# A change to a kernel

A Trainium2 kernel in raw Bass. Each change is traced through the code before it is run; then its result is given, and at the end why.

## The inputs

From the reference program:

~~~python
D_MODEL = 1024
BATCH = 1
SEQ = 512
DEPTH = 1
CHUNK = 64
EPS = 1e-6
D_MIX = D_MODEL
ATT_HEADS = 8
ATT_KV_HEADS = 2
ATT_HEAD_DIM = 64
ATT_REP = ATT_HEADS // ATT_KV_HEADS
WINDOW = 128
WIN_CHUNKS = WINDOW // CHUNK
ATT_WIDTH = ATT_HEADS * ATT_HEAD_DIM
KV_WIDTH = ATT_KV_HEADS * ATT_HEAD_DIM
SGU_WIDTH = D_MIX - ATT_WIDTH
SGU_GROUPS = 4
SGU_GROUP_DIM = SGU_WIDTH // SGU_GROUPS
SGU_LEN = 128
IN_WIDTH = ATT_WIDTH + 2 * KV_WIDTH + 2 * SGU_WIDTH
PEER_HEADS = 8
N_KEYS = 128
N_EXPERTS = N_KEYS * N_KEYS
PEER_TOPK = 16
D_KEY = 256
D_HALF = D_KEY // 2
PEER_TOKEN_BLOCK = 128
kernel_name = "hybrid_swa_sink_gmlp_peer_block"
_drawn_inputs = setup_inputs
def setup_inputs(seed: int = 0) -> dict:
    key = jax.random.key(seed)
    ks = jax.random.split(key, 20)
    D = D_MODEL
    nrm = lambda k, shape, s: jax.random.normal(k, shape, jnp.float32) * s
    gain = lambda k: 1.0 + nrm(k, (DEPTH, D), 0.05)
    return {
        "x": nrm(ks[0], (BATCH, SEQ, D), 1.0),
        "c": nrm(ks[1], (BATCH, D), 1.0),
        "w_ada": nrm(ks[2], (DEPTH, D, 6 * D), 0.5 * D ** -0.5),
        "b_ada": nrm(ks[3], (DEPTH, 6 * D), 0.01),
        "g_pre_mix": gain(ks[4]),
        "g_post_mix": gain(ks[5]),
        "g_pre_ffn": gain(ks[6]),
        "g_post_ffn": gain(ks[7]),
        "w_in": nrm(ks[8], (DEPTH, D, IN_WIDTH), D ** -0.5),
        "attn_sinks": nrm(ks[9], (DEPTH, ATT_HEADS), 1.0),
        "sgu_norm": 1.0 + nrm(ks[10], (DEPTH, SGU_WIDTH), 0.05),
        "sgu_w": nrm(ks[11], (DEPTH, SGU_GROUPS, SGU_LEN, SGU_LEN), SGU_LEN ** -0.5),
        "sgu_b": 1.0 + nrm(ks[12], (DEPTH, SGU_GROUPS, SGU_LEN), 0.1),
        "w_out": nrm(ks[13], (DEPTH, D_MIX, D), D_MIX ** -0.5),
        "peer_query": nrm(ks[14], (DEPTH, D, PEER_HEADS * D_KEY), D ** -0.5),
        "peer_keys": nrm(ks[15], (DEPTH, PEER_HEADS, 2, N_KEYS, D_HALF), D_HALF ** -0.5),
        "peer_down": nrm(ks[16], (DEPTH, N_EXPERTS, D), D ** -0.5),
        "peer_up": nrm(ks[17], (DEPTH, N_EXPERTS, D), D ** -0.5),
    }
def setup_inputs(seed=0):
    import zlib
    import numpy as np
    out = dict(_drawn_inputs(seed))
    spreads = {}
    factors = {'g_post_ffn': 4.136, 'attn_sinks': 4.288}
    for name, (base, spread) in spreads.items():
        noise = np.random.default_rng([zlib.crc32(name.encode()), seed]).standard_normal(out[name].shape)
        drawn = base * np.exp(spread * noise) if base else spread * noise
        out[name] = __import__('jax').numpy.asarray(drawn.astype(out[name].dtype))
    for name, factor in factors.items():
        out[name] = (out[name] * factor).astype(out[name].dtype)
    return out
~~~

## The kernel

This version passes the check below. Parts that the changes do not touch are left out, as marked.

~~~python
from contextlib import ExitStack
import concourse.bass as bass
from concourse import mybir
F32 = mybir.dt.float32
F32R = mybir.dt.float32r
U32 = mybir.dt.uint32
ALU = mybir.AluOpType
ACT = mybir.ActivationFunctionType
AXX = mybir.AxisListType.X
P = 128
D = 1024
T = 512
KT = D // P
NB = T // P
HEADS, KV_HEADS, HD = 8, 2, 64
CHUNK = 64
ATT = HEADS * HD
KVW = KV_HEADS * HD
SGU = D - ATT
GROUPS = SGU // P
IN_W = ATT + 2 * KVW + 2 * SGU
K_AT, V_AT = ATT, ATT + KVW
U_AT, SV_AT = ATT + 2 * KVW, ATT + 2 * KVW + SGU
PH = 8
TOPK = 16
KEYS = 128
TILES = KEYS
EPS = 1e-6
LOWEST = -3.0e38
ADA_COLUMN_A = [2, 3, 0, 1]
ADA_ROW_1 = [4, 5]
ADA_COLUMN_B = [8, 9, 6, 7]
ADA_ROW_2 = [10, 11]
ADA_ORDER = ADA_COLUMN_A + ADA_ROW_1 + ADA_COLUMN_B + ADA_ROW_2
ADA_SLOTS = 3
SH1, SC1, SH2, SC2 = 0, 8, 24, 32
ROW_C, ROW_B, ROW_G1, ROW_G2, ROWS = 0, 8, 56, 64, 72
Z_SV, Z_U, Z_K, Z_Q, Z_V, Z_VS, Z_JOBS = 0, 4, 8, 9, 13, 14, 15
Z_BANKS = [5, 6, 7, 1, 2, 3, 4]
HEAD_STEPS = 3 * 20 + 5
TB = 8
GROUP = 2
class Chain:
    def __init__(self, eng, sem):
        self.eng, self.sem, self.base, self.n = eng, sem, 0, 0
    def mark(self, ins):
        ins.then_inc(self.sem, 1)
        self.n += 1
    def wait(self):
        self.eng.wait_ge(self.sem, self.base + self.n)
    def link(self, ins):
        self.mark(ins)
        self.wait()
    def enter(self, turn, per_turn):
        self.before, self.per_turn = self.base + self.n, per_turn
        self.base, self.n = turn * per_turn + self.before, 0
    def leave(self, turns):
        assert self.n == self.per_turn, self.n
        self.base, self.n = self.before + turns * self.per_turn, 0
class Region:
    def __init__(self, nc, start, limit):
        self.nc, self.at, self.limit = nc, start, limit
# ... lines 63 to 70 left out
def build_block(nc, x, c, w_ada, b_ada, g_pre_mix, g_post_mix, g_pre_ffn, g_post_ffn, w_in, attn_sinks,
                sgu_norm, sgu_w, sgu_b, w_out, peer_query, peer_keys, peer_down, peer_up, out):
    ctx = ExitStack()
    with ctx:
        def sem(name):
            return ctx.enter_context(nc.semaphore(name))
        base, limit = -(-nc.sbuf_base // 32) * 32, nc.sbuf_usable_end
        kept = Region(nc, base, limit)
        ident = kept("ident", [P])
# ... lines 80 to 86 left out
        svsum = kept("svsum", [NB])
        x1 = kept("x1", [NB, D])
        gg2 = kept("gg2", [D])
        h2_at = kept.at
        h2hi = kept("h2hi", [KT, T], F32R)
        h2lo = kept("h2lo", [KT, T], F32R)
        rest_at = kept.at
# ... lines 94 to 102 left out
        HTW = CHUNK + T
# ... lines 104 to 112 left out
        wT = r("wT", [GROUPS, P])
        c_col = r("c_col", [KT])
        c_bc = r("c_bc", [KT, P])
        sgub = r("sgub", [GROUPS, P])
        sgun = r("sgun", [SGU])
        sinks = r("sinks", [HEADS])
        amax = r("amax", [HEADS])
        asum = r("asum", [HEADS])
        asink = r("asink", [HEADS])
        rows = r("rows", [P])
        sgw = r("sgw", [GROUPS, P])
        ajunk = sgw[:].rearrange("p g i -> p (g i)")
        r = Region(nc, hT_at, w_in_at)
        s_sb = [r(f"s_sb{i}", [HEADS, P]) for i in range(2)]
        pT = [r(f"pT{i}", [HEADS, P]) for i in range(2)]
        r = Region(nc, w_in_at, ada_at)
# ... lines 129 to 131 left out
        xn2 = r("xn2", [NB, D])
# ... lines 133 to 139 left out
        htmp = [r(f"htmp{i}", [T]) for i in range(2)]
# ... lines 141 to 152 left out
        best = r("best", [NB, PH, TOPK])
        bsum = r("bsum", [NB, PH])
        pick = r("pick", [3, NB, PH, TOPK])
        r = Region(nc, rest_at, w_in_at)
        pickT = r("pickT", [3, T])
        onehot2 = [r(f"onehot2_{i}", [TB, KEYS]) for i in range(2)]
        gated1 = [r(f"gated1_{i}", [TB, KEYS]) for i in range(2)]
        r = Region(nc, r.at, limit)
        stage = [r(f"stage{i}", [KEYS, P]) for i in range(2)]
        r = Region(nc, rest_at, limit)
        y = r("y", [NB, D])
        down = [r(f"down{i}", [D]) for i in range(2)]
        up = [r(f"up{i}", [D]) for i in range(2)]
        gate = [r(f"gate{i}", [T]) for i in range(2)]
        dhi = [r(f"dhi{i}", [KT, P], F32R) for i in range(2)]
        dlo = [r(f"dlo{i}", [KT, P], F32R) for i in range(2)]
        uhi = [[r(f"uhi{g}{i}", [D], F32R) for i in range(GROUP)] for g in range(2)]
        ulo = [[r(f"ulo{g}{i}", [D], F32R) for i in range(GROUP)] for g in range(2)]
        gel = [r(f"gel{i}", [T]) for i in range(2)]
        acts = [r(f"acts{i}", [T]) for i in range(2)]
        ahi = [[r(f"ahi{g}{i}", [T], F32R) for i in range(GROUP)] for g in range(2)]
        alo = [[r(f"alo{g}{i}", [T], F32R) for i in range(GROUP)] for g in range(2)]
        junk = r("junk", [D])
        bank = [ctx.enter_context(nc.psum_tensor(f"bank{i}", [P, 512], F32)) for i in range(8)]
        gates_dram = nc.dram_tensor("gates_dram", [TILES, KEYS, T], F32).ap()
        x_v = x[0].rearrange("(b p) d -> b p d", p=P)
        out_v = out[0].rearrange("(b p) d -> b p d", p=P)
        ada_v = w_ada[0].rearrange("(k p) n -> p k n", p=P)
# ... lines 181 to 186 left out
        def row(ap):
            return ap.broadcast_to([P] + list(ap.shape[1:]))
        def one(view, n):
            return view[bass.ds(n, 1)].rearrange("o p m -> (o p) m")
# ... lines 191 to 195 left out
        stored = [sem(f"stored{i}") for i in range(2)]
        down_in = [sem(f"down_in{i}") for i in range(2)]
        up_in = [sem(f"up_in{i}") for i in range(2)]
        gate_in = [sem(f"gate_in{i}") for i in range(2)]
        out_done = sem("out_done")
        ident_ok, zeros_ok = sem("ident_ok"), sem("zeros_ok")
        pe_rows, pe_wT, ada_used, pe_h1, pe_z = (sem(n) for n in ("pe_rows", "pe_wT", "ada_used", "pe_h1", "pe_z"))
        pe_s, pe_pt, pe_o, pe_sgu, pe_mix = (sem(n) for n in ("pe_s", "pe_pt", "pe_o", "pe_sgu", "pe_mix"))
        pe_keys, pe_h2, pe_q, pe_sc, pe_pick = (sem(n) for n in ("pe_keys", "pe_h2", "pe_q", "pe_sc", "pe_pick"))
        pe_g, pe_t, pe_d, pe_u = (sem(n) for n in ("pe_g", "pe_t", "pe_d", "pe_u"))
        act_silu, act_ss, act_root, act_h1, act_z, act_sv = (
            sem(n) for n in ("act_silu", "act_ss", "act_root", "act_h1", "act_z", "act_sv"))
        act_s, act_exp, act_pt, act_o = (sem(n) for n in ("act_s", "act_exp", "act_pt", "act_o"))
        act_keys, act_h2, act_wq, act_q, act_sc, act_gexp, act_pick, act_g = (
            sem(n) for n in ("act_keys", "act_h2", "act_wq", "act_q", "act_sc", "act_gexp", "act_pick", "act_g"))
        act_dhi, act_uhi, act_gelu, act_ahi = (sem(n) for n in ("act_dhi", "act_uhi", "act_gelu", "act_ahi"))
        dve = sem("dve")
        dve_c, dve_ms, dve_xn1, dve_mod, dve_h1, dve_wT = (
            sem(n) for n in ("dve_c", "dve_ms", "dve_xn1", "dve_mod", "dve_h1", "dve_wT"))
        dve_center, dve_vn, dve_sgu, dve_sub, dve_p, dve_gg = (
            sem(n) for n in ("dve_center", "dve_vn", "dve_sgu", "dve_sub", "dve_p", "dve_gg"))
        dve_mix, dve_x1, dve_xn2, dve_htmp, dve_h2 = (
            sem(n) for n in ("dve_mix", "dve_x1", "dve_xn2", "dve_htmp", "dve_h2"))
        dve_top, dve_pair, dve_sel, dve_bsub, dve_pick, dve_hot = (
            sem(n) for n in ("dve_top", "dve_pair", "dve_sel", "dve_bsub", "dve_pick", "dve_hot"))
        dve_dlo, dve_act, dve_alo, dve_y = (sem(n) for n in ("dve_dlo", "dve_act", "dve_alo", "dve_y"))
        pool_wq, pool_hit, pool_ulo, pool = (sem(n) for n in ("pool_wq", "pool_hit", "pool_ulo", "pool"))
        block = ctx.enter_context(nc.Block())
        @block.sync
        def _(sp):
# ... lines 226 to 257 left out
            def load_wq(h, s):
                sp.dma_start(wq[s][:], wq_v[:, :, bass.ds(h * 256 + s * P, P)]).then_inc(wq_in[s], 16)
# ... lines 260 to 263 left out
                    sp.wait_ge(act_wq, 2 * h - 1 + s)
                    sp.wait_ge(pool_wq, 2 * h - 1 + s)
                    load_wq(h, s)
            for b in range(NB):
                sp.wait_ge(act_g, (b + 1) * (P // 4))
                sp.dma_start(gates_dram[:, :, b * P:(b + 1) * P].rearrange("i p t -> p i t"),
                             stage[b % 2][:]).then_inc(stored[b % 2], 16)
            for s in range(2):
                sp.wait_ge(stored[s], 16 * NB // 2)
            def load_tile(n, s):
                sp.dma_start(down[s][:], one(down_v, n)).then_inc(down_in[s], 16)
                sp.dma_start(up[s][:], one(up_v, n)).then_inc(up_in[s], 16)
                sp.dma_start(gate[s][:], one(gates_dram, n)).then_inc(gate_in[s], 16)
# ... lines 277 to 292 left out
        def _(gp):
            gp.memset(ident[:], 0.0).then_inc(pool, 1)
            gp.iota(iota[:], pattern=[[1, P]], base=0, channel_multiplier=0,
                    allow_small_or_imprecise_dtypes=True).then_inc(ident_ok, 1)
            gp.wait_ge(pool, 1)
            gp.affine_select(out=ident[:], in_=ident[:], compare_op=ALU.not_equal, fill=1.0, base=0,
                             pattern=[[-1, P]], channel_multiplier=1).then_inc(ident_ok, 1)
            gp.wait_ge(ident_ok, 2)
            gp.memset(hT[:, :, 0:CHUNK], 0.0).then_inc(zeros_ok, 1)
            gp.wait_ge(zeros_ok, 1)
            gp.memset(kT[:, 0:CHUNK], 0.0).then_inc(zeros_ok, 1)
            gp.wait_ge(zeros_ok, 2)
            gp.memset(wT[CHUNK:P, :, 0:CHUNK], 0.0).then_inc(zeros_ok, 1)
            def split_wq(h):
                for s in range(2):
                    gp.wait_ge(act_wq, 2 * h + s + 1)
                    gp.tensor_tensor(wqlo[s][:], wq[s][:], wqhi[s][:].bitcast(F32), ALU.subtract).then_inc(pool_wq, 1)
            def weigh_hits(h):
                gp.wait_ge(dve_pair, 2 * h + 2)
                for s in range(2):
                    gp.tensor_tensor(hit[s][:], hit[s][:],
                                     topf[:, s].unsqueeze(2).broadcast_to([P, NB, TOPK, TOPK]),
                                     ALU.mult).then_inc(pool_hit, 1)
            split_wq(0)
            with gp.Fori(1, PH) as h:
                split_wq(h)
                weigh_hits(h - 1)
            weigh_hits(PH - 1)
            gp.wait_ge(stored[0], 16 * NB // 2)
            gp.wait_ge(stored[1], 16 * NB // 2)
            def split_up(i, g):
                for s in range(2):
                    n = 2 * i + s
                    gp.wait_ge(act_uhi, n + 1)
                    gp.tensor_tensor(ulo[g][s][:], up[s][:], uhi[g][s][:].bitcast(F32), ALU.subtract).then_inc(pool_ulo, 1)
            with gp.Fori(0, TILES // (2 * GROUP)) as i:
                for g in range(2):
                    split_up(2 * i + g, g)
        @block.scalar
        def _(act):
            act.dma_start(sgw[:], sgu_w[0].rearrange("g i j -> i g j")).then_inc(misc_in, 16)
# ... lines 334 to 419 left out
            for j in range(KT):
                act.wait_ge(dve_htmp, j + 1)
                act.activation(h2hi[:, j, :], htmp[j % 2][:], ACT.Copy).then_inc(act_h2, 1)
            def head(h, first=False):
                for s in range(2):
                    act.wait_ge(wq_in[s], 16 * h + 16)
                    if not first:
                        act.wait_ge(pe_q, 2 * h)
                    act.activation(wqhi[s][:], wq[s][:], ACT.Copy).then_inc(act_wq, 1)
                for s in range(2):
                    act.wait_ge(pe_q, 2 * h + s + 1)
                    if not first:
                        act.wait_ge(pe_sc, 2 * h)
                    act.activation(pqT[s][:], bank[1 + s][:], ACT.Copy).then_inc(act_q, 1)
                for s in range(2):
                    act.wait_ge(pe_sc, 2 * h + s + 1)
                    if not first:
                        act.wait_ge(dve_top, h)
                    act.activation(score[s][:].rearrange("p b k -> p (b k)"), bank[3 + s][:],
                                   ACT.Copy).then_inc(act_sc, 1)
# ... lines 440 to 444 left out
                           pick[:, 2].rearrange("p b h k -> p (b h k)"), ACT.Exp).then_inc(act_gexp, 1)
            for k in range(3):
                act.wait_ge(pe_pick, k + 1)
                act.activation(pickT[:, k, :], bank[5 + k][:], ACT.Copy).then_inc(act_pick, 1)
            for b in range(NB):
                if b >= 2:
                    act.wait_ge(stored[b % 2], 16)
                with act.Fori(0, P // (2 * TB)) as i:
# ... lines 453 to 457 left out
                                bank[1 + 2 * u + s][:].rearrange("p (t i) -> p t i", t=4),
                                ACT.Copy).then_inc(act_g, 1)
            for s in range(2):
                act.wait_ge(stored[s], 16 * NB // 2)
            def down_hi(n, s):
                for k in range(2):
                    act.wait_ge(pe_t, 2 * n + k + 1)
                    act.activation(dhi[s][:, 4 * k:4 * k + 4, :].rearrange("p k e -> p (k e)"), bank[k][:],
                                   ACT.Copy).then_inc(act_dhi, 1)
            def tile(i, g, s, first=False, second=False, last=False):
                n = 2 * i + s
                if not last:
                    down_hi(n + 1, 1 - s)
                if not first and not second:
                    act.wait_ge(pe_u, 8 * (i - 1))
                act.wait_ge(up_in[s], 16 * i + 16)
                act.activation(uhi[g][s][:], up[s][:], ACT.Copy).then_inc(act_uhi, 1)
                act.wait_ge(pe_d, n + 1)
                if not first:
                    act.wait_ge(dve_act, n - 1)
                act.activation(gel[s][:], bank[2 + s][:], ACT.Gelu).then_inc(act_gelu, 1)
                act.wait_ge(dve_act, n + 1)
                act.activation(ahi[g][s][:], acts[s][:], ACT.Copy).then_inc(act_ahi, 1)
            down_hi(0, 0)
            for g in range(2):
                for s in range(2):
                    tile(g, g, s, first=g == 0, second=g == 1)
            with act.Fori(1, TILES // 4 - 1) as i:
                for g in range(2):
                    for s in range(2):
                        tile(2 * i + g, g, s)
            for g in range(2):
                for s in range(2):
                    tile(TILES // 2 - 2 + g, g, s, last=g == 1 and s == 1)
            for b in range(NB):
                act.wait_ge(dve_y, 8 * (TILES // 2))
                act.activation(junk[:], y[:, b, :], ACT.Square, accum_out=ssq[:, 24 + b:25 + b]).then_inc(act_ss, 1)
                act.wait_ge(act_ss, NB + 3 * NB + b + 1)
            act.wait_ge(dve_ms, 3 + 2 * NB)
            act.activation(root[:, 16:20], ssq[:, 24:28], ACT.Sqrt).then_inc(act_root, 1)
        @block.vector
        def _(ve):
            ch = Chain(ve, dve)
            def mean_square(dst, src, width):
                return ve.tensor_scalar(dst, src, 1.0 / width, EPS, ALU.mult, ALU.add)
# ... lines 503 to 615 left out
            for j in range(KT + 1):
                if j < KT:
                    ve.wait_ge(pe_h2, j + 1)
                    if j >= 2:
                        ve.wait_ge(dve_h2, j - 1)
                    ve.tensor_scalar(htmp[j % 2][:], bank[1 + j % 4][:], scale2[:, j:j + 1],
                                     modc[:, SH2 + j:SH2 + j + 1], ALU.mult, ALU.add).then_inc(dve_htmp, 1)
                if j >= 1:
                    ve.wait_ge(act_h2, j)
# ... lines 625 to 687 left out
            ch.link(ve.reciprocal(bsum[:], bsum[:]))
            ve.tensor_tensor(pick[:, 2], best[:], bsum[:].unsqueeze(3).broadcast_to([P, NB, PH, TOPK]),
                             ALU.mult).then_inc(dve_pick, 1)
            ve.wait_ge(act_pick, 3)
            def hot_rows(m, u):
                tokens = bass.ds(m * TB, TB)
                ve.tensor_tensor(onehot2[u][:], iota[:].unsqueeze(1).broadcast_to([P, TB, KEYS]),
                                 pickT[:, 1, tokens].unsqueeze(2).broadcast_to([P, TB, KEYS]), ALU.is_equal).then_inc(dve_hot, 1)
                for k in range(TB):
                    ve.tensor_scalar(gated1[u][:, k, :], iota[:], pickT[:, 0, bass.ds(m * TB + k, 1)],
                                     pickT[:, 2, bass.ds(m * TB + k, 1)], ALU.is_equal, ALU.mult).then_inc(dve_hot, 1)
            for u in range(2):
                hot_rows(u, u)
            with ve.Fori(1, T // (2 * TB)) as i:
                for u in range(2):
                    ve.wait_ge(pe_g, 4 * i + 2 * u - 2)
                    hot_rows(2 * i + u, u)
            for s in range(2):
                ve.wait_ge(stored[s], 16 * NB // 2)
            ch.link(ve.memset(y[:], 0.0))
            def down_lo(n, s):
                if n is not None:
                    ve.wait_ge(pe_d, n - 1)
                for k in range(2):
                    ve.wait_ge(act_dhi, 2 * (0 if n is None else n) + k + 1)
                    part = slice(4 * k, 4 * k + 4)
                    ve.tensor_tensor(dlo[s][:, part, :].rearrange("p k e -> p (k e)"), bank[k][:],
                                     dhi[s][:, part, :].rearrange("p k e -> p (k e)").bitcast(F32),
                                     ALU.subtract).then_inc(dve_dlo, 1)
            def add_y(i, q):
                ve.wait_ge(pe_u, 8 * i + q + 1)
                part = y[:, q // 2, (q % 2) * 512:(q % 2) * 512 + 512]
                ve.tensor_tensor(part, part, bank[4 + q % 4][:], ALU.add).then_inc(dve_y, 1)
            def tile(i, g, s, first=False, last=False):
                n = 2 * i + s
                if not last:
                    down_lo(n + 1, 1 - s)
                if not first:
                    for q in range(4 * s, 4 * s + 4):
                        add_y(i - 1, q)
                ve.wait_ge(act_gelu, n + 1)
                ve.wait_ge(gate_in[s], 16 * i + 16)
                if not first:
                    ve.wait_ge(dve_alo, n - 1)
                ve.tensor_tensor(acts[s][:], gel[s][:], gate[s][:], ALU.mult).then_inc(dve_act, 1)
                ve.wait_ge(act_ahi, n + 1)
                ve.tensor_tensor(alo[g][s][:], acts[s][:], ahi[g][s][:].bitcast(F32), ALU.subtract).then_inc(dve_alo, 1)
            down_lo(None, 0)
            for g in range(2):
                for s in range(2):
                    tile(g, g, s, first=g == 0)
            with ve.Fori(1, TILES // 4 - 1) as i:
                for g in range(2):
                    for s in range(2):
                        tile(2 * i + g, g, s)
            for g in range(2):
                for s in range(2):
                    tile(TILES // 2 - 2 + g, g, s, last=g == 1 and s == 1)
            for q in range(8):
                add_y(TILES // 2 - 1, q)
            ve.wait_ge(act_ss, NB + 3 * NB + NB)
            mean_square(ssq[:, 24:28], ssq[:, 24:28], D).then_inc(dve_ms, 1)
            ve.wait_ge(act_root, 2 + 2 * NB + 1)
# ... lines 751 to 757 left out
        def _(pe):
# ... lines 759 to 900 left out
                    last = pe.transpose(bank[5 + m % 2][:, k * P:(k + 1) * P], keys[:, 4 * m + k, :], ident[:])
                last.then_inc(pe_keys, 1)
            pe.wait_ge(dve_xn2, NB)
            for j in range(KT):
                if j >= 4:
                    pe.wait_ge(dve_htmp, j - 3)
                for b in range(NB):
                    last = pe.transpose(bank[1 + j % 4][:, b * P:(b + 1) * P], xn2[:, b, j * P:(j + 1) * P], ident[:])
                last.then_inc(pe_h2, 1)
            pe.wait_ge(act_h2, KT)
            pe.wait_ge(dve_h2, KT)
            pe.wait_ge(act_keys, 4)
            def head(h, first=False):
                for s in range(2):
                    pe.wait_ge(act_wq, 2 * h + s + 1)
                    pe.wait_ge(pool_wq, 2 * h + s + 1)
                    for k in range(KT):
                        pe.matmul(bank[1 + s][:], wqhi[s][:, k, :], h2hi[:, k, :], start=k == 0, stop=False)
                        pe.matmul(bank[1 + s][:], wqhi[s][:, k, :], h2lo[:, k, :], start=False, stop=False)
                        last = pe.matmul(bank[1 + s][:], wqlo[s][:, k, :], h2hi[:, k, :], start=False, stop=k == KT - 1)
                    last.then_inc(pe_q, 1)
                for s in range(2):
                    pe.wait_ge(act_q, 2 * h + s + 1)
                    if not first:
                        pe.wait_ge(act_sc, 2 * h)
                    for b in range(NB):
                        last = pe.matmul(bank[3 + s][:, b * P:(b + 1) * P], pqT[s][:, b * P:(b + 1) * P],
                                         keysT[:, bass.ds(2 * h + s, 1), :].rearrange("p o k -> p (o k)"),
                                         start=True, stop=True)
                    last.then_inc(pe_sc, 1)
# ... lines 931 to 933 left out
            pe.wait_ge(dve_pick, 1)
            pe.wait_ge(dve_sel, 2 * PH)
            for k in range(3):
                for b in range(NB):
                    last = pe.transpose(bank[5 + k][:, b * P:(b + 1) * P], pick[:, k, b].rearrange("p h k -> p (h k)"), ident[:])
                last.then_inc(pe_pick, 1)
            def gate_products(m, u, first=False):
                pe.wait_ge(dve_hot, 9 * m + 9)
                for s in range(2):
                    if not first:
                        pe.wait_ge(act_g, 2 * m + s - 3)
                    for k in range(4):
                        last = pe.matmul(bank[1 + 2 * u + s][:, k * P:(k + 1) * P], onehot2[u][:, 4 * s + k, :],
                                         gated1[u][:, 4 * s + k, :], start=True, stop=True)
                    last.then_inc(pe_g, 1)
            for u in range(2):
                gate_products(u, u, first=True)
            with pe.Fori(1, T // (2 * TB)) as i:
                for u in range(2):
                    gate_products(2 * i + u, u)
            def transpose_down(n, s, first=False):
                pe.wait_ge(down_in[s], 8 * (n - s) + 16)
                for k in range(2):
                    if not first:
                        pe.wait_ge(dve_dlo, 2 * n + k - 1)
                    for q in range(4):
                        at = (4 * k + q) * P
                        last = pe.transpose(bank[k][:, q * P:(q + 1) * P], down[s][:, at:at + P], ident[:])
                    last.then_inc(pe_t, 1)
            def multiply_down(n, s, first=False):
                pe.wait_ge(dve_dlo, 2 * n + 2)
                if not first:
                    pe.wait_ge(act_gelu, n - 1)
                for k in range(KT):
                    pe.matmul(bank[2 + s][:], dhi[s][:, k, :], h2hi[:, k, :], start=k == 0, stop=False)
                    pe.matmul(bank[2 + s][:], dhi[s][:, k, :], h2lo[:, k, :], start=False, stop=False)
                    last = pe.matmul(bank[2 + s][:], dlo[s][:, k, :], h2hi[:, k, :], start=False, stop=k == KT - 1)
                last.then_inc(pe_d, 1)
            def multiply_up(i, g, q, first=False):
                if q < 4 and not first:
                    pe.wait_ge(dve_y, 8 * i + q - 3)
                elif q >= 4:
                    pe.wait_ge(dve_y, 8 * i + q - 3)
                rows_, half = slice((q // 2) * P, (q // 2 + 1) * P), slice((q % 2) * 512, (q % 2) * 512 + 512)
                for s in range(GROUP):
                    pe.matmul(bank[4 + q % 4][:], ahi[g][s][:, rows_], uhi[g][s][:, half], start=s == 0, stop=False)
                    pe.matmul(bank[4 + q % 4][:], ahi[g][s][:, rows_], ulo[g][s][:, half], start=False, stop=False)
                    last = pe.matmul(bank[4 + q % 4][:], alo[g][s][:, rows_], uhi[g][s][:, half],
                                     start=False, stop=s == GROUP - 1)
                last.then_inc(pe_u, 1)
            def group_ready(i):
                pe.wait_ge(dve_alo, 2 * i + 2)
                pe.wait_ge(pool_ulo, 2 * i + 2)
            def tile(i, g, s, first=False, second=False, last=False):
                n = 2 * i + s
                if not last:
                    transpose_down(n + 1, 1 - s)
                multiply_down(n, s, first=first)
                if not first:
                    if s == 0:
                        group_ready(i - 1)
                    for q in range(4 * s, 4 * s + 4):
                        multiply_up(i - 1, 1 - g, q, first=second)
            transpose_down(0, 0, first=True)
            for g in range(2):
# ... lines 999 to 1005 left out
                for s in range(2):
                    tile(TILES // 2 - 2 + g, g, s, last=g == 1 and s == 1)
            group_ready(TILES // 2 - 1)
            for q in range(8):
                multiply_up(TILES // 2 - 1, 1, q)
_INS = ["x", "c", "w_ada", "b_ada", "g_pre_mix", "g_post_mix", "g_pre_ffn", "g_post_ffn", "w_in", "attn_sinks",
        "sgu_norm", "sgu_w", "sgu_b", "w_out", "peer_query", "peer_keys", "peer_down", "peer_up"]
def kernel(**inputs):
# ... lines 1014 to 1018 left out
    args = [nc.dram_tensor(n, a.shape, mybir.dt.from_np(a.dtype), kind="ExternalInput").ap() for n, a in arrays.items()]
    result = nc.dram_tensor("out_x", arrays["in_x"].shape, F32, kind="ExternalOutput").ap()
# ... lines 1021 to 1024 left out
~~~

## The check

Each version is built for the chip and then run in the instruction-level simulator with its race detector on. The run must end, and the outputs must be finite and agree with the reference within bounds. A version can fail by a data race, a semaphore race, a deadlock, NaN or inf, wrong values, a read of memory that it has not written, or a refusal by the build. The simulator fills memory that was never written with NaN and refuses most reads of bytes that still belong to an earlier tile.

## Change 1, to the kernel above

~~~diff
--- before.py
+++ after.py
@@ -39,6 +39,10 @@
 Z_BANKS = [5, 6, 7, 1, 2, 3, 4]
 HEAD_STEPS = 3 * 20 + 5
 TB = 8
+GB = NB - 1
+TD = GB * P
+PICKS = PH * TOPK
+OUTS = 2 * GB
 GROUP = 2
 class Chain:
     def __init__(self, eng, sem):
@@ -87,6 +91,11 @@
         svsum = kept("svsum", [NB])
         x1 = kept("x1", [NB, D])
         gg2 = kept("gg2", [D])
+        h2nat_at = kept.at
+        h2nat = kept("h2nat", [D])
+        ids_at = kept.at
+        ids = kept("ids", [PICKS], U32)
+        gate3 = kept("gate3", [PICKS])
         h2_at = kept.at
         h2hi = kept("h2hi", [KT, T], F32R)
         h2lo = kept("h2lo", [KT, T], F32R)
@@ -113,8 +122,6 @@
         wT = r("wT", [GROUPS, P])
         c_col = r("c_col", [KT])
         c_bc = r("c_bc", [KT, P])
-        sgub = r("sgub", [GROUPS, P])
-        sgun = r("sgun", [SGU])
         sinks = r("sinks", [HEADS])
         amax = r("amax", [HEADS])
         asum = r("asum", [HEADS])
@@ -122,6 +129,9 @@
         rows = r("rows", [P])
         sgw = r("sgw", [GROUPS, P])
         ajunk = sgw[:].rearrange("p g i -> p (g i)")
+        r = Region(nc, h2nat_at, ids_at)
+        sgub = r("sgub", [GROUPS, P])
+        sgun = r("sgun", [SGU])
         r = Region(nc, hT_at, w_in_at)
         s_sb = [r(f"s_sb{i}", [HEADS, P]) for i in range(2)]
         pT = [r(f"pT{i}", [HEADS, P]) for i in range(2)]
@@ -154,7 +164,7 @@
         bsum = r("bsum", [NB, PH])
         pick = r("pick", [3, NB, PH, TOPK])
         r = Region(nc, rest_at, w_in_at)
-        pickT = r("pickT", [3, T])
+        pickT = r("pickT", [3, TD])
         onehot2 = [r(f"onehot2_{i}", [TB, KEYS]) for i in range(2)]
         gated1 = [r(f"gated1_{i}", [TB, KEYS]) for i in range(2)]
         r = Region(nc, r.at, limit)
@@ -163,18 +173,25 @@
         y = r("y", [NB, D])
         down = [r(f"down{i}", [D]) for i in range(2)]
         up = [r(f"up{i}", [D]) for i in range(2)]
-        gate = [r(f"gate{i}", [T]) for i in range(2)]
+        gate = [r(f"gate{i}", [TD]) for i in range(2)]
         dhi = [r(f"dhi{i}", [KT, P], F32R) for i in range(2)]
         dlo = [r(f"dlo{i}", [KT, P], F32R) for i in range(2)]
         uhi = [[r(f"uhi{g}{i}", [D], F32R) for i in range(GROUP)] for g in range(2)]
         ulo = [[r(f"ulo{g}{i}", [D], F32R) for i in range(GROUP)] for g in range(2)]
-        gel = [r(f"gel{i}", [T]) for i in range(2)]
-        acts = [r(f"acts{i}", [T]) for i in range(2)]
-        ahi = [[r(f"ahi{g}{i}", [T], F32R) for i in range(GROUP)] for g in range(2)]
-        alo = [[r(f"alo{g}{i}", [T], F32R) for i in range(GROUP)] for g in range(2)]
+        gel = [r(f"gel{i}", [TD]) for i in range(2)]
+        acts = [r(f"acts{i}", [TD]) for i in range(2)]
+        ahi = [[r(f"ahi{g}{i}", [TD], F32R) for i in range(GROUP)] for g in range(2)]
+        alo = [[r(f"alo{g}{i}", [TD], F32R) for i in range(GROUP)] for g in range(2)]
         junk = r("junk", [D])
+        rows_d = [r(f"rows_d{i}", [D]) for i in range(4)]
+        rows_u = [r(f"rows_u{i}", [D]) for i in range(4)]
+        idx_d = [r(f"idx_d{i}", [1], U32) for i in range(4)]
+        idx_u = [r(f"idx_u{i}", [1], U32) for i in range(4)]
+        dots = r("dots", [4])
+        gel3 = r("gel3", [4])
+        coef = r("coef", [4])
         bank = [ctx.enter_context(nc.psum_tensor(f"bank{i}", [P, 512], F32)) for i in range(8)]
-        gates_dram = nc.dram_tensor("gates_dram", [TILES, KEYS, T], F32).ap()
+        gates_dram = nc.dram_tensor("gates_dram", [TILES, KEYS, TD], F32).ap()
         x_v = x[0].rearrange("(b p) d -> b p d", p=P)
         out_v = out[0].rearrange("(b p) d -> b p d", p=P)
         ada_v = w_ada[0].rearrange("(k p) n -> p k n", p=P)
@@ -197,18 +214,21 @@
         down_in = [sem(f"down_in{i}") for i in range(2)]
         up_in = [sem(f"up_in{i}") for i in range(2)]
         gate_in = [sem(f"gate_in{i}") for i in range(2)]
+        rows_d_in = [sem(f"rows_d_in{i}") for i in range(4)]
+        rows_u_in = [sem(f"rows_u_in{i}") for i in range(4)]
         out_done = sem("out_done")
         ident_ok, zeros_ok = sem("ident_ok"), sem("zeros_ok")
         pe_rows, pe_wT, ada_used, pe_h1, pe_z = (sem(n) for n in ("pe_rows", "pe_wT", "ada_used", "pe_h1", "pe_z"))
         pe_s, pe_pt, pe_o, pe_sgu, pe_mix = (sem(n) for n in ("pe_s", "pe_pt", "pe_o", "pe_sgu", "pe_mix"))
         pe_keys, pe_h2, pe_q, pe_sc, pe_pick = (sem(n) for n in ("pe_keys", "pe_h2", "pe_q", "pe_sc", "pe_pick"))
-        pe_g, pe_t, pe_d, pe_u = (sem(n) for n in ("pe_g", "pe_t", "pe_d", "pe_u"))
+        pe_g, pe_t, pe_d, pe_u, pe_hn = (sem(n) for n in ("pe_g", "pe_t", "pe_d", "pe_u", "pe_hn"))
         act_silu, act_ss, act_root, act_h1, act_z, act_sv = (
             sem(n) for n in ("act_silu", "act_ss", "act_root", "act_h1", "act_z", "act_sv"))
         act_s, act_exp, act_pt, act_o = (sem(n) for n in ("act_s", "act_exp", "act_pt", "act_o"))
         act_keys, act_h2, act_wq, act_q, act_sc, act_gexp, act_pick, act_g = (
             sem(n) for n in ("act_keys", "act_h2", "act_wq", "act_q", "act_sc", "act_gexp", "act_pick", "act_g"))
-        act_dhi, act_uhi, act_gelu, act_ahi = (sem(n) for n in ("act_dhi", "act_uhi", "act_gelu", "act_ahi"))
+        act_dhi, act_uhi, act_gelu, act_ahi, act_hn, act_g3 = (
+            sem(n) for n in ("act_dhi", "act_uhi", "act_gelu", "act_ahi", "act_hn", "act_g3"))
         dve = sem("dve")
         dve_c, dve_ms, dve_xn1, dve_mod, dve_h1, dve_wT = (
             sem(n) for n in ("dve_c", "dve_ms", "dve_xn1", "dve_mod", "dve_h1", "dve_wT"))
@@ -219,7 +239,10 @@
         dve_top, dve_pair, dve_sel, dve_bsub, dve_pick, dve_hot = (
             sem(n) for n in ("dve_top", "dve_pair", "dve_sel", "dve_bsub", "dve_pick", "dve_hot"))
         dve_dlo, dve_act, dve_alo, dve_y = (sem(n) for n in ("dve_dlo", "dve_act", "dve_alo", "dve_y"))
-        pool_wq, pool_hit, pool_ulo, pool = (sem(n) for n in ("pool_wq", "pool_hit", "pool_ulo", "pool"))
+        dve_ids, dve_dot, dve_coef, dve_add = (sem(n) for n in ("dve_ids", "dve_dot", "dve_coef", "dve_add"))
+        pool_wq, pool_hit, pool_ulo, pool_idx, pool = (
+            sem(n) for n in ("pool_wq", "pool_hit", "pool_ulo", "pool_idx", "pool"))
+        STORED = [16 * len(range(s, GB, 2)) for s in range(2)]
         block = ctx.enter_context(nc.Block())
         @block.sync
         def _(sp):
@@ -264,12 +287,12 @@
                     sp.wait_ge(act_wq, 2 * h - 1 + s)
                     sp.wait_ge(pool_wq, 2 * h - 1 + s)
                     load_wq(h, s)
-            for b in range(NB):
+            for b in range(GB):
                 sp.wait_ge(act_g, (b + 1) * (P // 4))
                 sp.dma_start(gates_dram[:, :, b * P:(b + 1) * P].rearrange("i p t -> p i t"),
                              stage[b % 2][:]).then_inc(stored[b % 2], 16)
             for s in range(2):
-                sp.wait_ge(stored[s], 16 * NB // 2)
+                sp.wait_ge(stored[s], STORED[s])
             def load_tile(n, s):
                 sp.dma_start(down[s][:], one(down_v, n)).then_inc(down_in[s], 16)
                 sp.dma_start(up[s][:], one(up_v, n)).then_inc(up_in[s], 16)
@@ -318,16 +341,36 @@
                 split_wq(h)
                 weigh_hits(h - 1)
             weigh_hits(PH - 1)
-            gp.wait_ge(stored[0], 16 * NB // 2)
-            gp.wait_ge(stored[1], 16 * NB // 2)
-            def split_up(i, g):
-                for s in range(2):
-                    n = 2 * i + s
+            gp.wait_ge(stored[0], STORED[0])
+            gp.wait_ge(stored[1], STORED[1])
+            gp.wait_ge(dve_ids, 1)
+            ch = Chain(gp, pool_idx)
+            def gather(rows_, table, idx, n, k):
+                ch.link(gp.tensor_copy(idx[k][:], ids[:, bass.ds(n, 1)]))
+                gp.nop(nofuse=True)
+                return gp.indirect_dma_start(rows_[k][:], None, table[0], bass.IndirectOffsetOnAxis(ap=idx[k][:, 0:1], axis=0))
+            def gather_up(n, k, first=False):
+                if not first:
+                    gp.wait_ge(dve_add, n - 3)
+                gather(rows_u, peer_up, idx_u, n, k).then_inc(rows_u_in[k], 16)
+            def turn(i, first=False, second=False):
+                for k in range(4):
+                    n = 4 * i + k
+                    if not first:
+                        gather_up(n - 4, k, first=second)
+                        gp.wait_ge(dve_dot, n - 3)
+                    gather(rows_d, peer_down, idx_d, n, k).then_inc(rows_d_in[k], 16)
                     gp.wait_ge(act_uhi, n + 1)
+                    g, s = k // 2, k % 2
                     gp.tensor_tensor(ulo[g][s][:], up[s][:], uhi[g][s][:].bitcast(F32), ALU.subtract).then_inc(pool_ulo, 1)
-            with gp.Fori(0, TILES // (2 * GROUP)) as i:
-                for g in range(2):
-                    split_up(2 * i + g, g)
+            turn(0, first=True)
+            turn(1, second=True)
+            with gp.Fori(2, PICKS // 4) as i:
+                ch.enter(i - 2, 8)
+                turn(i)
+                ch.leave(PICKS // 4 - 2)
+            for k in range(4):
+                gather_up(PICKS - 4 + k, k)
         @block.scalar
         def _(act):
             act.dma_start(sgw[:], sgu_w[0].rearrange("g i j -> i g j")).then_inc(misc_in, 16)
@@ -420,6 +463,9 @@
             for j in range(KT):
                 act.wait_ge(dve_htmp, j + 1)
                 act.activation(h2hi[:, j, :], htmp[j % 2][:], ACT.Copy).then_inc(act_h2, 1)
+            for s in range(2):
+                act.wait_ge(pe_hn, 4 * s + 4)
+                act.activation(h2nat[:, s * 512:s * 512 + 512], bank[7 * s][:], ACT.Copy).then_inc(act_hn, 1)
             def head(h, first=False):
                 for s in range(2):
                     act.wait_ge(wq_in[s], 16 * h + 16)
@@ -445,8 +491,8 @@
                            pick[:, 2].rearrange("p b h k -> p (b h k)"), ACT.Exp).then_inc(act_gexp, 1)
             for k in range(3):
                 act.wait_ge(pe_pick, k + 1)
-                act.activation(pickT[:, k, :], bank[5 + k][:], ACT.Copy).then_inc(act_pick, 1)
-            for b in range(NB):
+                act.activation(pickT[:, k, :], bank[5 + k][:, 0:TD], ACT.Copy).then_inc(act_pick, 1)
+            for b in range(GB):
                 if b >= 2:
                     act.wait_ge(stored[b % 2], 16)
                 with act.Fori(0, P // (2 * TB)) as i:
@@ -458,7 +504,7 @@
                                 bank[1 + 2 * u + s][:].rearrange("p (t i) -> p t i", t=4),
                                 ACT.Copy).then_inc(act_g, 1)
             for s in range(2):
-                act.wait_ge(stored[s], 16 * NB // 2)
+                act.wait_ge(stored[s], STORED[s])
             def down_hi(n, s):
                 for k in range(2):
                     act.wait_ge(pe_t, 2 * n + k + 1)
@@ -469,15 +515,18 @@
                 if not last:
                     down_hi(n + 1, 1 - s)
                 if not first and not second:
-                    act.wait_ge(pe_u, 8 * (i - 1))
+                    act.wait_ge(pe_u, OUTS * (i - 1))
                 act.wait_ge(up_in[s], 16 * i + 16)
                 act.activation(uhi[g][s][:], up[s][:], ACT.Copy).then_inc(act_uhi, 1)
                 act.wait_ge(pe_d, n + 1)
                 if not first:
                     act.wait_ge(dve_act, n - 1)
-                act.activation(gel[s][:], bank[2 + s][:], ACT.Gelu).then_inc(act_gelu, 1)
+                act.activation(gel[s][:], bank[2 + s][:, 0:TD], ACT.Gelu).then_inc(act_gelu, 1)
                 act.wait_ge(dve_act, n + 1)
                 act.activation(ahi[g][s][:], acts[s][:], ACT.Copy).then_inc(act_ahi, 1)
+            def gelu_dots(i):
+                act.wait_ge(dve_dot, 4 * i)
+                act.activation(gel3[:], dots[:], ACT.Gelu).then_inc(act_g3, 1)
             down_hi(0, 0)
             for g in range(2):
                 for s in range(2):
@@ -486,11 +535,16 @@
                 for g in range(2):
                     for s in range(2):
                         tile(2 * i + g, g, s)
+                        if g == 0 and s == 0:
+                            gelu_dots(i)
             for g in range(2):
                 for s in range(2):
                     tile(TILES // 2 - 2 + g, g, s, last=g == 1 and s == 1)
+                    if g == 0 and s == 0:
+                        gelu_dots(TILES // 4 - 1)
+            gelu_dots(TILES // 4)
             for b in range(NB):
-                act.wait_ge(dve_y, 8 * (TILES // 2))
+                act.wait_ge(dve_y, OUTS * (TILES // 2)) if b < GB else act.wait_ge(dve_add, PICKS)
                 act.activation(junk[:], y[:, b, :], ACT.Square, accum_out=ssq[:, 24 + b:25 + b]).then_inc(act_ss, 1)
                 act.wait_ge(act_ss, NB + 3 * NB + b + 1)
             act.wait_ge(dve_ms, 3 + 2 * NB)
@@ -618,6 +672,7 @@
                     ve.wait_ge(pe_h2, j + 1)
                     if j >= 2:
                         ve.wait_ge(dve_h2, j - 1)
+                        ve.wait_ge(pe_hn, j - 1)
                     ve.tensor_scalar(htmp[j % 2][:], bank[1 + j % 4][:], scale2[:, j:j + 1],
                                      modc[:, SH2 + j:SH2 + j + 1], ALU.mult, ALU.add).then_inc(dve_htmp, 1)
                 if j >= 1:
@@ -688,6 +743,13 @@
             ch.link(ve.reciprocal(bsum[:], bsum[:]))
             ve.tensor_tensor(pick[:, 2], best[:], bsum[:].unsqueeze(3).broadcast_to([P, NB, PH, TOPK]),
                              ALU.mult).then_inc(dve_pick, 1)
+            ve.wait_ge(dve_pick, 1)
+            number = best[:, GB].rearrange("p h k -> p (h k)")
+            ch.mark(ve.tensor_copy(gate3[:], pick[:, 2, GB].rearrange("p h k -> p (h k)")))
+            ch.link(ve.scalar_tensor_tensor(out=number, in0=pick[:, 0, GB].rearrange("p h k -> p (h k)"),
+                                            scalar=float(KEYS), in1=pick[:, 1, GB].rearrange("p h k -> p (h k)"),
+                                            op0=ALU.mult, op1=ALU.add))
+            ve.tensor_copy(ids[:], number).then_inc(dve_ids, 1)
             ve.wait_ge(act_pick, 3)
             def hot_rows(m, u):
                 tokens = bass.ds(m * TB, TB)
@@ -698,12 +760,12 @@
                                      pickT[:, 2, bass.ds(m * TB + k, 1)], ALU.is_equal, ALU.mult).then_inc(dve_hot, 1)
             for u in range(2):
                 hot_rows(u, u)
-            with ve.Fori(1, T // (2 * TB)) as i:
+            with ve.Fori(1, TD // (2 * TB)) as i:
                 for u in range(2):
                     ve.wait_ge(pe_g, 4 * i + 2 * u - 2)
                     hot_rows(2 * i + u, u)
             for s in range(2):
-                ve.wait_ge(stored[s], 16 * NB // 2)
+                ve.wait_ge(stored[s], STORED[s])
             ch.link(ve.memset(y[:], 0.0))
             def down_lo(n, s):
                 if n is not None:
@@ -714,17 +776,34 @@
                     ve.tensor_tensor(dlo[s][:, part, :].rearrange("p k e -> p (k e)"), bank[k][:],
                                      dhi[s][:, part, :].rearrange("p k e -> p (k e)").bitcast(F32),
                                      ALU.subtract).then_inc(dve_dlo, 1)
-            def add_y(i, q):
-                ve.wait_ge(pe_u, 8 * i + q + 1)
+            def add_y(i, g, q):
+                ve.wait_ge(pe_u, OUTS * i + q + 1)
                 part = y[:, q // 2, (q % 2) * 512:(q % 2) * 512 + 512]
-                ve.tensor_tensor(part, part, bank[4 + q % 4][:], ALU.add).then_inc(dve_y, 1)
-            def tile(i, g, s, first=False, last=False):
-                n = 2 * i + s
+                ve.tensor_tensor(part, part, bank[4 + (OUTS * g + q) % 4][:], ALU.add).then_inc(dve_y, 1)
+            def dot(n, k, turn):
+                ve.wait_ge(rows_d_in[k], 4 * (n - k) + 16)
+                if k or turn is not None:
+                    ve.wait_ge(dve_dot, n)
+                if turn is not None:
+                    ve.wait_ge(act_g3, turn)
+                ve.scalar_tensor_tensor(out=junk[:], in0=rows_d[k][:], scalar=1.0, in1=h2nat[:], op0=ALU.mult,
+                                        op1=ALU.mult, accum_out=dots[:, k:k + 1]).then_inc(dve_dot, 1)
+            def coefficients(i):
+                ve.wait_ge(act_g3, i)
+                ve.tensor_tensor(coef[:], gel3[:], gate3[:, bass.ds(4 * (i - 1), 4)], ALU.mult).then_inc(dve_coef, 1)
+                ve.wait_ge(dve_coef, i)
+            def add_up(n, k):
+                ve.wait_ge(rows_u_in[k], 4 * (n - k) + 16)
+                ve.scalar_tensor_tensor(out=y[:, GB, :], in0=rows_u[k][:], scalar=coef[:, k:k + 1], in1=y[:, GB, :],
+                                        op0=ALU.mult, op1=ALU.add).then_inc(dve_add, 1)
+                ve.wait_ge(dve_add, n + 1)
+            def tile(i, g, s, turn, first=False, last=False):
+                n, k = 2 * i + s, 2 * g + s
                 if not last:
                     down_lo(n + 1, 1 - s)
                 if not first:
-                    for q in range(4 * s, 4 * s + 4):
-                        add_y(i - 1, q)
+                    for q in range(3 * s, 3 * s + 3):
+                        add_y(i - 1, 1 - g, q)
                 ve.wait_ge(act_gelu, n + 1)
                 ve.wait_ge(gate_in[s], 16 * i + 16)
                 if not first:
@@ -732,19 +811,27 @@
                 ve.tensor_tensor(acts[s][:], gel[s][:], gate[s][:], ALU.mult).then_inc(dve_act, 1)
                 ve.wait_ge(act_ahi, n + 1)
                 ve.tensor_tensor(alo[g][s][:], acts[s][:], ahi[g][s][:].bitcast(F32), ALU.subtract).then_inc(dve_alo, 1)
+                if turn is not None and k == 0:
+                    coefficients(turn)
+                if turn is not None:
+                    add_up(n - 4, k)
+                dot(n, k, turn)
             down_lo(None, 0)
             for g in range(2):
                 for s in range(2):
-                    tile(g, g, s, first=g == 0)
+                    tile(g, g, s, None, first=g == 0)
             with ve.Fori(1, TILES // 4 - 1) as i:
                 for g in range(2):
                     for s in range(2):
-                        tile(2 * i + g, g, s)
+                        tile(2 * i + g, g, s, i)
             for g in range(2):
                 for s in range(2):
-                    tile(TILES // 2 - 2 + g, g, s, last=g == 1 and s == 1)
-            for q in range(8):
-                add_y(TILES // 2 - 1, q)
+                    tile(TILES // 2 - 2 + g, g, s, TILES // 4 - 1, last=g == 1 and s == 1)
+            coefficients(TILES // 4)
+            for q in range(OUTS):
+                add_y(TILES // 2 - 1, 1, q)
+                if q < 4:
+                    add_up(PICKS - 4 + q, q)
             ve.wait_ge(act_ss, NB + 3 * NB + NB)
             mean_square(ssq[:, 24:28], ssq[:, 24:28], D).then_inc(dve_ms, 1)
             ve.wait_ge(act_root, 2 + 2 * NB + 1)
@@ -901,12 +988,20 @@
                     last = pe.transpose(bank[5 + m % 2][:, k * P:(k + 1) * P], keys[:, 4 * m + k, :], ident[:])
                 last.then_inc(pe_keys, 1)
             pe.wait_ge(dve_xn2, NB)
-            for j in range(KT):
-                if j >= 4:
-                    pe.wait_ge(dve_htmp, j - 3)
-                for b in range(NB):
-                    last = pe.transpose(bank[1 + j % 4][:, b * P:(b + 1) * P], xn2[:, b, j * P:(j + 1) * P], ident[:])
-                last.then_inc(pe_h2, 1)
+            for j in range(KT + 1):
+                if j < KT:
+                    if j >= 4:
+                        pe.wait_ge(dve_htmp, j - 3)
+                    for b in range(NB):
+                        last = pe.transpose(bank[1 + j % 4][:, b * P:(b + 1) * P], xn2[:, b, j * P:(j + 1) * P], ident[:])
+                    last.then_inc(pe_h2, 1)
+                if j >= 1:
+                    k = j - 1
+                    pe.wait_ge(dve_htmp, k + 1)
+                    if k == 4:
+                        pe.wait_ge(dve_gg, 4)
+                    pe.transpose(bank[7 * (k // 4)][:, (k % 4) * P:(k % 4 + 1) * P], htmp[k % 2][:, GB * P:T],
+                                 ident[:]).then_inc(pe_hn, 1)
             pe.wait_ge(act_h2, KT)
             pe.wait_ge(dve_h2, KT)
             pe.wait_ge(act_keys, 4)
@@ -934,7 +1029,7 @@
             pe.wait_ge(dve_pick, 1)
             pe.wait_ge(dve_sel, 2 * PH)
             for k in range(3):
-                for b in range(NB):
+                for b in range(GB):
                     last = pe.transpose(bank[5 + k][:, b * P:(b + 1) * P], pick[:, k, b].rearrange("p h k -> p (h k)"), ident[:])
                 last.then_inc(pe_pick, 1)
             def gate_products(m, u, first=False):
@@ -948,7 +1043,7 @@
                     last.then_inc(pe_g, 1)
             for u in range(2):
                 gate_products(u, u, first=True)
-            with pe.Fori(1, T // (2 * TB)) as i:
+            with pe.Fori(1, TD // (2 * TB)) as i:
                 for u in range(2):
                     gate_products(2 * i + u, u)
             def transpose_down(n, s, first=False):
@@ -965,21 +1060,19 @@
                 if not first:
                     pe.wait_ge(act_gelu, n - 1)
                 for k in range(KT):
-                    pe.matmul(bank[2 + s][:], dhi[s][:, k, :], h2hi[:, k, :], start=k == 0, stop=False)
-                    pe.matmul(bank[2 + s][:], dhi[s][:, k, :], h2lo[:, k, :], start=False, stop=False)
-                    last = pe.matmul(bank[2 + s][:], dlo[s][:, k, :], h2hi[:, k, :], start=False, stop=k == KT - 1)
+                    pe.matmul(bank[2 + s][:, 0:TD], dhi[s][:, k, :], h2hi[:, k, 0:TD], start=k == 0, stop=False)
+                    pe.matmul(bank[2 + s][:, 0:TD], dhi[s][:, k, :], h2lo[:, k, 0:TD], start=False, stop=False)
+                    last = pe.matmul(bank[2 + s][:, 0:TD], dlo[s][:, k, :], h2hi[:, k, 0:TD], start=False, stop=k == KT - 1)
                 last.then_inc(pe_d, 1)
             def multiply_up(i, g, q, first=False):
-                if q < 4 and not first:
-                    pe.wait_ge(dve_y, 8 * i + q - 3)
-                elif q >= 4:
-                    pe.wait_ge(dve_y, 8 * i + q - 3)
-                rows_, half = slice((q // 2) * P, (q // 2 + 1) * P), slice((q % 2) * 512, (q % 2) * 512 + 512)
+                if q >= 4 or not first:
+                    pe.wait_ge(dve_y, OUTS * i + q - 3)
+                got = bank[4 + (OUTS * g + q) % 4]
+                tokens, half = slice((q // 2) * P, (q // 2 + 1) * P), slice((q % 2) * 512, (q % 2) * 512 + 512)
                 for s in range(GROUP):
-                    pe.matmul(bank[4 + q % 4][:], ahi[g][s][:, rows_], uhi[g][s][:, half], start=s == 0, stop=False)
-                    pe.matmul(bank[4 + q % 4][:], ahi[g][s][:, rows_], ulo[g][s][:, half], start=False, stop=False)
-                    last = pe.matmul(bank[4 + q % 4][:], alo[g][s][:, rows_], uhi[g][s][:, half],
-                                     start=False, stop=s == GROUP - 1)
+                    pe.matmul(got[:], ahi[g][s][:, tokens], uhi[g][s][:, half], start=s == 0, stop=False)
+                    pe.matmul(got[:], ahi[g][s][:, tokens], ulo[g][s][:, half], start=False, stop=False)
+                    last = pe.matmul(got[:], alo[g][s][:, tokens], uhi[g][s][:, half], start=False, stop=s == GROUP - 1)
                 last.then_inc(pe_u, 1)
             def group_ready(i):
                 pe.wait_ge(dve_alo, 2 * i + 2)
@@ -992,7 +1085,7 @@
                 if not first:
                     if s == 0:
                         group_ready(i - 1)
-                    for q in range(4 * s, 4 * s + 4):
+                    for q in range(3 * s, 3 * s + 3):
                         multiply_up(i - 1, 1 - g, q, first=second)
             transpose_down(0, 0, first=True)
             for g in range(2):
@@ -1006,7 +1099,7 @@
                 for s in range(2):
                     tile(TILES // 2 - 2 + g, g, s, last=g == 1 and s == 1)
             group_ready(TILES // 2 - 1)
-            for q in range(8):
+            for q in range(OUTS):
                 multiply_up(TILES // 2 - 1, 1, q)
 _INS = ["x", "c", "w_ada", "b_ada", "g_pre_mix", "g_post_mix", "g_pre_ffn", "g_post_ffn", "w_in", "attn_sinks",
         "sgu_norm", "sgu_w", "sgu_b", "w_out", "peer_query", "peer_keys", "peer_down", "peer_up"]
~~~

### Trace

1. Hunks in order.
- Constants: GB=3, TD=384, PICKS=128, OUTS=6.
- New kept tensors `h2nat` [1024], `ids` [128] U32, `gate3` [128]; `sgub`, `sgun` move onto the bytes of `h2nat`.
- `pickT`, `gate`, `gel`, `acts`, `ahi`, `alo`, `gates_dram` shrink to TD; new `rows_d`, `rows_u` (4 x [1024] each), `idx_d`, `idx_u`, `dots`, `gel3`, `coef`.
- New semaphores; STORED = [32, 16].
- SP: stores for b<3.
- Pool: indirect gathers in `turn`, chain on `pool_idx`.
- ACT: copies of banks 0 and 7 into `h2nat`, `gelu_dots`, waits scaled by OUTS.
- DVE: wait on `pe_hn`; `gate3`, `number`, `ids`; `dot`, `coefficients`, `add_up`; bank index (6g+q)%4.
- PE: transposes of `htmp` into banks 0 and 7; TD-wide matmuls; q ranges of three.

2. Space. The region from `rest_at` holds y 16, down/up 16, gate 3, dhi/dlo 16, uhi/ulo 32, gel/acts 6, ahi/alo 12, junk 4, rows 32: 137 KiB against 112 before. Kept holds x1 16, gg2 4, h2hi/lo 32, new 5, ident 0.5: about 58, total about 195 of roughly 208 usable, plus unprinted kept tensors. The early regions shift up by 5 KiB, and 4 KiB is returned by moving `sgub`/`sgun` (2+2 KiB, exactly the 4096 bytes of `h2nat`). Lines 80-86 and most of 94-152 are left out, so no full total can be formed.

3. Is `h2nat` written over live `sgub`/`sgun`? ACT writes it after `pe_hn` >= 4, which follows `pe.wait_ge(dve_xn2, NB)`; xn2 is downstream of the mixing stage. The SGU readers are left out. The write is under the name `h2nat`, before any `dot`.

4. The h2 loop. PE at j: transposes, then waits `dve_htmp` >= j and transposes `htmp[(j-1)%2][:, 384:512]`. DVE at j>=2 waits `pe_hn` >= j-1, so the transpose k=j-2 has read the same slot before it is overwritten. No cycle: DVE j=2 needs `pe_hn` 1 (needs `dve_htmp` 1) and `pe_h2` 3 (issued after k=0). Bank 0 is read after `pe_hn` >= 4 while PE writes bank 7; bank 7 after 8. Earlier users of banks 0 and 7 (`dve_gg`) are left out. Bank 7 is next written by the pick transposes after `dve_pick`, which descends from later ACT instructions.

5. `ids`. `number` overwrites `best[:, 3]`; ACT's Exp into `best` precedes `dve_pick`, and `ve.wait_ge(dve_pick, 1)` orders the last read. Values reach 127*128+127 = 16383, exact in fp32. `ch.link` orders `number` before the copy and covers `gate3`; `gp.wait_ge(dve_ids, 1)` covers Pool. Which of pick 0 and 1 is the major key: the gate matmul has `onehot2` (pick 1) on partitions and `gated1` (pick 0) on the free index i, and `stage` goes out as "p i t" with i the tile, so the expert is pick0*128+pick1. It agrees. `pick` is read before its bytes are reused, since `hot_rows` follows on DVE.

6. STORED: b=0,2 give 32 on slot 0, b=1 gives 16. `act_g` per block is 32 as before; `if b >= 2` waits `stored[0]` 16. Each slot has one DMA in flight.

7. Pool chain. Turn 0 makes 4 links, turn 1 makes 8: before=12. Each loop trip makes 8, base (i-2)*8+12, leave gives 12+240=252. Does the copy to `idx_d[k]` overwrite an index a gather still reads? At n it follows `dve_dot` >= n-3, so dot n-4 ran, which waited `rows_d_in[k]` for gather n-4. For `idx_u`: `gather_up(m)` waits `dve_add` >= m-3, so add_up(m-4) finished. In turn 1 there is no earlier up gather. Counts: gather n=4i+k brings `rows_d_in[k]` to 16(i+1); `dot` waits 4*4i+16. For up, m=4j+k gives 16(j+1); same formula. Last: m=124+k waits 512, and 32 gathers give 512.

8. `dots`, `gel3`, `coef`. `gelu_dots(i)` waits `dve_dot` >= 4i, the four dots of turn i-1. Dots of turn i wait `act_g3` >= i before overwriting. `gel3` is rewritten by `gelu_dots(i+1)` after `dve_dot` >= 4i+4; those dots follow `coefficients(i)` and its `ve.wait_ge(dve_coef, i)`. `coef` is rewritten after each `add_up` has waited its own increment. `gate3` columns 4(i-1).. match picks n-4. `junk` writes are chained by `dve_dot` >= n; ACT's `junk` write follows `dve_y` 384, after `coefficients(32)`, after `dve_dot` 128.

9. Deadlock? Turn 1, k=0, n=4. Pool: gather_up(0), waits `dve_dot` 1, gather_d(4), waits `act_uhi` 5. ACT tile n=4 issues uhi after `pe_u` >= 6*(2-1)=6: multiply_up(0, q 0-5), in PE tiles n=2,3, needing `pool_ulo` 2 and `dve_y` 1,2 (add_y(0,q 0-2) in DVE tile 2). All earlier. DVE tile 4 ends with `coefficients(1)`: needs `gelu_dots(1)`, placed after ACT's tile 4, which needs `dve_act` 5 (issued earlier) and `dve_dot` 4. DVE tile 5's add_up(1) needs Pool past k=0, that is `act_uhi` 5. Pool's ulo(n) needed by PE `group_ready`; Pool at n waits only on dot n-4, add n-8 and uhi n. The end: gather_up(124+k) waits `dve_add` 121+k, reached in turn 31. The cycle does not form.

10. Up banks. Global index 6i+q, and g=i%2 gives (6g+q)%4 equal to (6i+q)%4, since 12 is a multiple of 4: a true rotation over banks 4-7. PE waits `dve_y` >= 6i+q-3, the add four back. With `second`, q=3 has no wait: bank 7 first use in this phase. i=0,q=4 waits 1. DVE passes 1-g like PE, and 1 for i=63. PE tile s=1 multiply_up(i-1, q=5) needs `dve_y` 6(i-1)+2, add_y q=1, in DVE tile s=0. Ordering of successive adds to one `y` part: add (i,q) waits `pe_u`, which waited `dve_y` of index four back, later than six back; DVE is in order, closed. ACT's uhi overwrite waits `pe_u` 6(i-1), all of group i-2. Pool's ulo follows `act_uhi`.

11. First `add_up` on `y[:, 3]` follows the linked memset. Final square of b=3 waits `dve_add` 128; total add_ups are 124+4. Gathered `rows_*` bytes overlay `stage`, guarded by both `stored` waits on Pool.

12. Operands. float32r matmuls with 384 columns fit one bank. The indirect DMA is on GpSimd with a U32 index written by a linked copy. `accum_out` on `scalar_tensor_tensor` is new; all inputs start at partition 0. Semaphores grow by 17; the printed ones are near 90 of the 256 on the core, of which some are reserved.

13. Weighing. Every printed count closes. The riskiest new access is the Pool copy over `idx_d[k]` while an earlier gather may read it, closed by `gp.wait_ge(dve_dot, n - 3)` through `rows_d_in`. Residual risks are space in the unprinted early regions, earlier users of banks 0 and 7, and register-indexed operands in the loops. The forecast is a pass.

Verdict before the run: it passes the check (chance of passing: 66 in 100).

### Result

The version passed the check.

## Why change 1 passed

A near version failed with a data race:

~~~text
RaceCondition: Single-core race (core 0)
WRITE(idx0_172) without proper synchronization with prior op READ(idx0_172) that updates rows_u_in0 to 16, but this WRITE only waited on rows_u_in0 >= 0.
Prior Instruction I-419 :  PL DMACopy out=[dt.float32@rows_u0_168_set:[[1024, 128], [1, 1024]]] in=[dt.float32@in_peer_up_set:[[1024, 16384], [1, 1024]], dt.uint32@idx0_172_set:[[1, 128], [1, 1]], R[Pool_last_index_417]] queue=qPoolDynamic mode=Copy oob_is_err=True cce_op=AluOpType.bypass single_packet=False ant_dge_precooked=False  update:S[rows_u_in0]+=16 update:S[pool_sent]++1
[cut]
~~~

From that version to this one (the hunks that bear on the fault; one other is left out):

~~~diff
--- before.py
+++ after.py
@@ -186,5 +186,6 @@
         rows_d = [r(f"rows_d{i}", [D]) for i in range(4)]
         rows_u = [r(f"rows_u{i}", [D]) for i in range(4)]
-        idx = [r(f"idx{i}", [1], U32) for i in range(4)]
+        idx_d = [r(f"idx_d{i}", [1], U32) for i in range(4)]
+        idx_u = [r(f"idx_u{i}", [1], U32) for i in range(4)]
         dots = r("dots", [4])
         gel3 = r("gel3", [4])
@@ -344,32 +345,31 @@
             gp.wait_ge(stored[1], STORED[1])
             gp.wait_ge(dve_ids, 1)
-            def gather(rows_, table, k):
-                return gp.indirect_dma_start(rows_[k][:], None, table[0], bass.IndirectOffsetOnAxis(ap=idx[k][:, 0:1], axis=0),
-                                             engine_sem=pool_sent)
+            ch = Chain(gp, pool_idx)
+            def gather(rows_, table, idx, n, k):
+                ch.link(gp.tensor_copy(idx[k][:], ids[:, bass.ds(n, 1)]))
+                gp.nop(nofuse=True)
+                return gp.indirect_dma_start(rows_[k][:], None, table[0], bass.IndirectOffsetOnAxis(ap=idx[k][:, 0:1], axis=0))
             def gather_up(n, k, first=False):
                 if not first:
-                    gp.wait_ge(dve_add, n - 7)
-                gather(rows_u, peer_up, k).then_inc(rows_u_in[k], 16)
+                    gp.wait_ge(dve_add, n - 3)
+                gather(rows_u, peer_up, idx_u, n, k).then_inc(rows_u_in[k], 16)
             def turn(i, first=False, second=False):
                 for k in range(4):
                     n = 4 * i + k
                     if not first:
-                        gather_up(n, k, first=second)
-                        gp.wait_ge(pool_sent, sent(n))
+                        gather_up(n - 4, k, first=second)
                         gp.wait_ge(dve_dot, n - 3)
-                    gp.tensor_copy(idx[k][:], ids[:, bass.ds(n, 1)]).then_inc(pool_idx, 1)
-                    gp.wait_ge(pool_idx, n + 1)
-                    gather(rows_d, peer_down, k).then_inc(rows_d_in[k], 16)
+                    gather(rows_d, peer_down, idx_d, n, k).then_inc(rows_d_in[k], 16)
                     gp.wait_ge(act_uhi, n + 1)
                     g, s = k // 2, k % 2
                     gp.tensor_tensor(ulo[g][s][:], up[s][:], uhi[g][s][:].bitcast(F32), ALU.subtract).then_inc(pool_ulo, 1)
-            def sent(n):
-                return 2 * (n - 4) + 5
             turn(0, first=True)
             turn(1, second=True)
             with gp.Fori(2, PICKS // 4) as i:
+                ch.enter(i - 2, 8)
                 turn(i)
+                ch.leave(PICKS // 4 - 2)
             for k in range(4):
-                gather_up(PICKS + k, k)
+                gather_up(PICKS - 4 + k, k)
         @block.scalar
         def _(act):
~~~

The fragile place is `gp.tensor_copy(idx[k][:], ids[:, bass.ds(n, 1)])`, which rewrites an index tile that an earlier `indirect_dma_start` read. The rule comes from the message: the checker asked here that the write be ordered after the gather's completion semaphore.

In the near version both gathers shared `idx[k]`. At n=4, k=0 the up gather I-419 read `idx0_172`, and the copy followed after waits on `pool_sent` and `dve_dot` only. `pool_sent` is the `engine_sem` of the gathers, and `dve_dot` >= 1 leads back to `rows_d_in[0]`, so the write had "only waited on rows_u_in0 >= 0" where 16 was needed.

This version splits the tile into `idx_d` and `idx_u`, and each write has a path to its own gather's completion. For `idx_u[k]`, `gp.wait_ge(dve_add, n - 3)` in `gather_up(4, 0)`, the first rewrite of `idx_u[0]` (turn 2), needs `add_up` 0, which ran `ve.wait_ge(rows_u_in[k], 4 * (n - k) + 16)`, that is 16. For `idx_d[k]`, `gp.wait_ge(dve_dot, n - 3)` at n=4 needs `dot` 0, which waited `rows_d_in[0]` >= 16. The same waits protect `rows_u[k]` and `rows_d[k]`, and `ch.link` orders each copy before its gather. Behaviour on the chip was not run.

The trace in hindsight. Step 7 decided it, closing both `idx_d` and `idx_u` through the gathers' completion semaphores; step 13 named only `idx_d`, while the near race was against the up gather's read. Step 12 is false twice: "Semaphores grow by 17" is 16 (8+1+2+4+1), and "near 90" is 100 printed. Step 3 named no line ordering `h2nat` before `dot`; no printed wait uses `act_hn`, and the order comes from DVE's waits on later ACT instructions, the nearest being `ve.wait_ge(act_ahi, n + 1)`. Steps 2 to 5 rested partly on left-out lines. "Overlay `stage`" in step 11 holds by the printed sizes: the `rows_*` tiles lie 105 to 137 KiB past `rest_at`, and `stage` spans 20.5 to 148.5 KiB. Step 9 is wrong that DVE tile 4 ends with `coefficients(1)`: `add_up` 0 and `dot` 4 follow it, and they need two gathers that Pool issues before its wait on `act_uhi` 5, so no cycle forms there. The pass settles, for the build and the simulator, space, the earlier users of banks 0 and 7, and the register-indexed operands.

To carry over. When a change adds indirect gathers with a reused index tile, trace each rewrite of that tile back to the completion semaphore of every gather that read it. A wait on the gather's `engine_sem`, or on an earlier gather's completion, did not satisfy the race detector.
